# A change to a kernel

A Trainium2 kernel in Tile. Each change is traced through the code before it is run; then its result is given, and at the end why.

## The inputs

From the reference program:

~~~python
D_MODEL = 2048
BATCH = 1
SEQ = 256
DEPTH = 1
N_HEADS = 16
QK_NOPE_DIM = 128
ROPE_DIM = 64
V_HEAD_DIM = 128
Q_LORA_RANK = 512
KV_LORA_RANK = 512
MLA_WIDTH = N_HEADS * V_HEAD_DIM
CONV_WIDTH = D_MODEL
CONV_K = 3
ROPE_THETA = 10000.0
RMS_EPS = 1e-6
BLOCK_Q = 128
IN_SPLIT = [
    Q_LORA_RANK,
    KV_LORA_RANK,
    ROPE_DIM,
    MLA_WIDTH,
    CONV_WIDTH,
    CONV_WIDTH,
    CONV_WIDTH,
    CONV_WIDTH,
    D_MODEL,
    D_MODEL,
]
IN_TOTAL = sum(IN_SPLIT)
kernel_name = "hybrid_mla_shortconv_gated_merge"
_drawn_inputs = setup_inputs
def setup_inputs(seed: int = 0) -> dict:
    key = jax.random.key(seed)
    ks = jax.random.split(key, 16)
    f32 = jnp.float32
    def w(k, shape, fan_in):
        return jax.random.normal(k, shape, f32) * (fan_in ** -0.5)
    def gain(k, n):
        return 1.0 + 0.02 * jax.random.normal(k, (n,), f32)
    x = jax.random.normal(ks[0], (BATCH, SEQ, D_MODEL), f32)
    start = jax.random.randint(ks[1], (BATCH, 1), 0, 1024, dtype=jnp.int32)
    positions = start + jnp.arange(SEQ, dtype=jnp.int32)[None, :]
    return {
        "x": x,
        "positions": positions,
        "pre_norm_g": gain(ks[2], D_MODEL),
        "w_in": w(ks[3], (D_MODEL, IN_TOTAL), D_MODEL),
        "q_a_norm_g": gain(ks[4], Q_LORA_RANK),
        "w_q_b": w(ks[5], (Q_LORA_RANK, N_HEADS * (QK_NOPE_DIM + ROPE_DIM)), Q_LORA_RANK),
        "kv_a_norm_g": gain(ks[6], KV_LORA_RANK),
        "w_kv_b": w(ks[7], (KV_LORA_RANK, N_HEADS * (QK_NOPE_DIM + V_HEAD_DIM)), KV_LORA_RANK),
        "conv_w": w(ks[8], (CONV_K, CONV_WIDTH), CONV_K),
        "w_o_mla": w(ks[9], (MLA_WIDTH, D_MODEL), MLA_WIDTH),
        "w_o_conv": w(ks[10], (CONV_WIDTH, D_MODEL), CONV_WIDTH),
        "w_out": w(ks[11], (D_MODEL, D_MODEL), D_MODEL),
        "post_norm_g": gain(ks[12], D_MODEL),
    }
def setup_inputs(seed=0):
    import zlib
    import numpy as np
    out = dict(_drawn_inputs(seed))
    spreads = {}
    factors = {'q_a_norm_g': 8.0, 'kv_a_norm_g': 8.0, 'post_norm_g': 4.103}
    for name, (base, spread) in spreads.items():
        noise = np.random.default_rng([zlib.crc32(name.encode()), seed]).standard_normal(out[name].shape)
        drawn = base * np.exp(spread * noise) if base else spread * noise
        out[name] = __import__('jax').numpy.asarray(drawn.astype(out[name].dtype))
    for name, factor in factors.items():
        out[name] = (out[name] * factor).astype(out[name].dtype)
    return out
~~~

## The kernel

This version passes the check below. Parts that the changes do not touch are left out, as marked.

~~~python
import math
from contextlib import ExitStack
import numpy as np
import concourse.bass as bass
import concourse.tile as tile
from concourse import mybir
from concourse._compat import with_exitstack
from concourse.masks import make_causal_mask, make_identity
F32 = mybir.dt.float32
F32R = mybir.dt.float32r
I32 = mybir.dt.int32
AF = mybir.ActivationFunctionType
ALU = mybir.AluOpType
PSUM = bass.MemoryType.PSUM
P = 128
S = 256
NT = S // P
D = 2048
KD = D // P
H = 16
DN = 128
DR = 64
DV = 128
R = 512
KR = R // P
HG = 2
NG = H // HG
HV = 4
NV = H // HV
EPS = 1e-6
SCALE = 1.0 / math.sqrt(DN + DR)
MASKED = -3e38
UNIT = 2048
LINE = 32
HALF = UNIT // 2
SQ = S // 4
XW = S + R
PAIRS = KD // 2
FAST = (0, 3, 5, 7)
PV = {}
# ... lines 41 to 47 left out
PV_N = _at
def _two_pi():
    from fractions import Fraction
    return Fraction("6.28318530717958647692528676655900576839433879875021164195")
def _parts_exact(bits, n):
    from fractions import Fraction
    x = _two_pi()
    out = []
    for _ in range(n):
        e = math.frexp(float(x))[1]
        q = Fraction(2) ** (e - bits)
        c = (x / q).__floor__() * q
        out.append(float(c))
        x -= c
    return out
FINE = _parts_exact(9, 7)
COARSE = _parts_exact(16, 3)
_terms = [(2.0**29 * c, 0, c) for c in FINE] + [(2.0**14 * c, 1, c) for c in FINE]
TERMS = [(w, c) for m, w, c in sorted(_terms, reverse=True) if m > 2.0**-29]
@with_exitstack
def tile_layer(ctx: ExitStack, tc: tile.TileContext, xw, w0, xb, x, pos, pvec, post_g, wc, wz, wcv, wkr, wqk, wqr, wv, cwr, wd, wp, wo, out):
    nc = tc.nc
    def matmul(*a, **kw):
        return tc.keep_in_program_order(nc.tensor.matmul(*a, **kw))
    const = ctx.enter_context(tc.tile_pool(name="const", bufs=1))
    top = ctx.enter_context(tc.tile_pool(name="top", bufs=1, side="right"))
    ssq = top.tile([P, NT, LINE // 2], F32, name="ssq")
    part = top.tile([P, LINE], F32, name="part")[:, :NT]
    row_s = [top.tile([P, LINE], F32, name=f"fss{t}")[:, :1] for t in range(NT)]
    row_r = [top.tile([P, LINE], F32, name=f"frr{t}")[:, :1] for t in range(NT)]
    ident = top.tile([P, P], F32, name="ident")
    top.tile([P, 184 - P], F32, name="top_pad")
    wpool = ctx.enter_context(tc.tile_pool(name="wpool", bufs=1))
    psum = ctx.enter_context(tc.tile_pool(name="psum", bufs=1, space=PSUM))
    dram = ctx.enter_context(tc.tile_pool(name="dram", bufs=1, space=bass.MemoryType.DRAM))
    plan = []
    def add(ap, width=UNIT):
        plan.append((ap, width))
        return len(plan) - 1
    u_qa = [add(xw[i - 3] if i > 2 else None, 2 * XW) for i in range(KD // 2)]
    u_ckv = [add(wc[k]) for k in range(4)]
    u_kr = add(wkr, HALF)
# ... lines 90 to 103 left out
    for i, j in order:
        if i == "z":
            u_gate[j // 4][j % 4] = add(wz[j // 4, j % 4])
        elif i in ("a", "r", "v"):
            u_grp[i, j] = add({"a": wqk, "r": wqr, "v": wv}[i][j], R if i == "r" else UNIT)
        else:
            u_head[i][j] = add(wcv[i, j])
    pair_order = {(n, c): list(range(PAIRS)) for n in range(4) for c in range(2)}
    pair_order[0, 0] = [1, 2, 4, 0, 6, 3, 5, 7]
    for b in ((1, 0), (1, 1)):
        pair_order[b] = [0, 1, 3, 2, 5, 4, 7, 6]
    pair_order[3, 0] = [0, 1, 3, 4, 2, 6, 5, 7]
    pair_order[3, 1] = [0, 1, 3, 4, 2, 6, 5, 7]
    fast = {(n, c): FAST[: {(0, 0): 2, (0, 1): 3}.get((n, c), 4)] for n in range(2) for c in range(2)}
    fast.update({(2, 0): (4, 6), (2, 1): (4, 6, 2), (3, 0): (2, 5), (3, 1): (2, 5)})
    u_d, seven = {}, set()
    for n in range(4):
        for c in range(2):
            for k in pair_order[n, c]:
                u_d[n, c, k] = add(wd[n, c, k])
                if k in fast[n, c]:
                    seven.add(u_d[n, c, k])
    out_fast = (3, 5, 7)
    u_pair, u_out = {}, {}
    out_order = [f"p{k}" for k in range(PAIRS)] + [f"c{k}" for k in range(4)]
    for kind, k in out_order:
        k = int(k)
        if kind == "p":
            u_pair[k] = add(wp[k])
        else:
            u_out[2, k] = add(wo[0, k])
    seven.update(u_pair[k] for k in out_fast)
    u_out.update({(3, kk): add(wo[1, kk]) for kk in range(4)})
    raws, splits, early = {}, {}, {}
    pinned = {"on": False}
    between_halves = {}
    done = {"raw": 0, "split": 0}
    def load_raw(i):
        ap, w = plan[i]
        t = early.get(i)
        if t is None:
            t = wpool.tile([P, UNIT], F32, name=f"raw{i}", tag="raw", bufs=3)
        if i == 0:
            pieces = [(S, XW, w0), (XW, 2 * XW, xb[0])]
        elif i in (1, 2):
            pieces = [(j * XW, (j + 1) * XW, xb[2 * i - 1 + j]) for j in range(2)]
        else:
            pieces = [(0, w, ap)]
        for a, b, piece in pieces:
            nc.sync.dma_start(out=t[:, a:b], in_=piece)
        raws[i] = t
        if i == u_qa[5]:
            tc.keep_in_program_order(nc.sync.dma_start(out=tables_pi, in_=pos))
        if i == u_ckv[1]:
            tc.keep_in_program_order(nc.sync.dma_start(out=x_tok, in_=x))
    def split_unit(i):
        t, w = raws.pop(i), plan[i][1]
        parts, close = [], None
        if i == u_kr:
            t = t[:, :w].rearrange("p (k c) -> p k c", k=KD)
            for h in range(2):
                both = wpool.tile([P, HALF], F32R, name=f"whi{i}_{h}", tag="whi", bufs=5)
                both = both[:, :].rearrange("p (k j c) -> p k j c", k=KD // 2, j=2)
                ks = slice(h * KD // 2, (h + 1) * KD // 2)
                split_act(both[:, :, 0], both[:, :, 1], t[:, ks])
                parts.append(both.rearrange("p k j c -> p k (j c)"))
            splits[i] = parts
            return
        if i <= u_qa[-1]:
            hi, lo = (wpool.tile([P, HALF], F32R, name=f"{o}{i}", tag=o, bufs=5) for o in ("whi", "wlo"))
            for j in range(2):
                k, o = 2 * i + j, j * XW
                src = x_first if k == 0 else t[:, o : o + S]
                split_scaled(x_both, src, k)
                split_act(hi[:, j * R : (j + 1) * R], lo[:, j * R : (j + 1) * R], t[:, o + S : o + XW], True)
            splits[i] = [(hi, lo)]
            return
        if i in seven:
            splits[i] = split_seven(i, t)
            return
        for h in range(0, w, HALF):
            n = min(HALF, w - h)
            if u_out[3, 0] <= i < u_out[3, 3]:
                pool = op if i == u_out[3, 2] else op_w
                hi, lo = (pool.tile([P, HALF], F32R, name=f"w{o}{i}_{h}") for o in ("hi", "lo"))
            else:
                hi = wpool.tile([P, HALF], F32R, name=f"whi{i}_{h}", tag="whi", bufs=5)
                lo = wpool.tile([P, HALF], F32R, name=f"wlo{i}_{h}", tag="wlo", bufs=5)
            split_act(hi[:, :n], lo[:, :n], t[:, h : h + n], i == u_head[0][1], i in (u_grp["r", 0], u_grp["v", 0], u_head[0][0]))
            parts.append((hi, lo))
            if not h and i in between_halves:
                close = between_halves.pop(i)()
        if close is not None:
            close()
        splits[i] = parts
    def split_seven(i, t):
        hi, lo = (wpool.tile([P, HALF], F32R, name=f"{o}{i}", tag=o, bufs=5) for o in ("whi", "wlo"))
        hi2, lo2 = part_hi(f"ph{i}"), part_lo(f"pl{i}")
        ta, tb = (sums(f"ts{i}_{j}") for j in range(2))
        ha, hb = (sums_hi(f"th{i}_{j}") for j in range(2))
        la, lb = (sums_lo(f"tl{i}_{j}") for j in range(2))
        plus = lambda o, a, b: in_order(nc.vector.tensor_tensor(o, a, b, op=ALU.add))
        two = lambda a: a.rearrange("p (j c) -> p j c", j=2)
        def blocks():
            split_act(hi[:, :], lo[:, :], t[:, :HALF])
            split_act(hi2[:, :], lo2[:, :], t[:, HALF : 3 * R])
        if pinned["on"]:
            blocks()
        plus(two(ta[:, :]), two(t[:, :HALF]), t[:, 3 * R :].unsqueeze(1).to_broadcast([P, 2, R]))
        plus(tb[:, :R], ta[:, :R], t[:, R:HALF])
        plus(tb[:, R:], tb[:, :R], t[:, HALF : 3 * R])
        if not pinned["on"]:
            blocks()
        split_act(ha[:, :], la[:, :], ta[:, :])
        split_act(hb[:, :], lb[:, :], tb[:, :])
        f = lambda a: (a[:, :R], a[:, R:])
        (b11, b22), (t1, t3), (t2, t4) = (list(zip(f(h), f(l))) for h, l in ((hi, lo), (ha, la), (hb, lb)))
        return {"b11": b11, "b22": b22, "b21": (hi2[:, :], lo2[:, :]), "t1": t1, "t2": t2, "t3": t3, "t4": t4}
    def ahead(i, raw=3, split=1):
        while done["raw"] < min(i + raw, len(plan)):
            load_raw(done["raw"])
            done["raw"] += 1
        while done["split"] < min(i + 1 + split, len(plan)):
            while done["raw"] <= done["split"]:
                load_raw(done["raw"])
                done["raw"] += 1
            split_unit(done["split"])
            done["split"] += 1
    def take(i):
        ahead(i)
        parts = splits.pop(i)
        if i in seven:
            return parts
        def piece(j, n):
            o = j * n
            h, o = o // HALF, o % HALF
            return parts[h][0][:, o : o + n], parts[h][1][:, o : o + n]
        return piece
    def bank(name, tag="mm", bufs=4):
        return psum.tile([P, 512], F32, name=name, tag=tag, bufs=bufs)
    def product(ps, a, b, first, last):
        (ah, al), (bh, bl) = a, b
        matmul(ps, ah, bh, start=first, stop=False)
        matmul(ps, ah, bl, start=False, stop=False)
        matmul(ps, al, bh, start=False, stop=last)
    def first_parts(blocks):
        for ps, w, both, first, _ in blocks:
            matmul(ps[:, :], w[0], both, start=first, stop=False)
    def second_parts(blocks):
        for ps, w, both, _, last in blocks:
            matmul(ps[:, :S], w[1], both[:, :S], start=False, stop=last)
    def in_order(i):
        return tc.keep_in_program_order(i) if pinned["on"] else i
    def split_act(hi, lo, src, keep=False, later=False):
        a = nc.scalar.activation(hi, src, AF.Copy)
        b = nc.vector.tensor_tensor(lo, src, hi.bitcast(F32), op=ALU.subtract)
        if keep or pinned["on"]:
            tc.keep_in_program_order(a)
        if keep or later or pinned["on"]:
            tc.keep_in_program_order(b)
    pv = const.tile([P, -(-PV_N // LINE) * LINE + S], F32, name="pv")
    nc.scalar.dma_start(out=pv[:, :], in_=pvec)
    x_first = pv[:, -(-PV_N // LINE) * LINE :]
    def col(name, k=0):
        o, _ = PV[name]
        return pv[:, o + k : o + k + 1]
    mhalf = const.tile([P, 1], F32, name="mhalf")
    nc.gpsimd.memset(mhalf[:, :], -0.5)
    hpi = const.tile([P, 1], F32, name="hpi")
    nc.gpsimd.memset(hpi[:, :], math.pi / 2)
    warm = const.tile([P, 1], F32, name="warm")
    nc.scalar.activation(warm[:, :], mhalf[:, :], AF.Sigmoid)
    idle = bank("idle", tag="st", bufs=1)
    one = nc.const_aps.tensor(1.0, [P, P], F32)
    for _ in range(8):
        matmul(idle[:, :P], one, one, start=True, stop=True)
    const.tile([P, LINE - 8 + 112], F32, name="const_pad")
    low = const.tile([P, HALF], F32, name="low", tag="low", bufs=1)
    cos_t, sin_t, r_x = (low[:, i * S : (i + 1) * S] for i in range(3))
    r_both = const.tile([P, LINE], F32, name="r_both")
    nc.gpsimd.memset(r_both[:, :], 0.0)
    r_col, r_sq = r_both[:, :NT], r_both[:, NT : 2 * NT]
    main = ctx.enter_context(ExitStack())
    hp = main.enter_context(tc.tile_pool(name="hp", bufs=1))
    x_both = hp.tile([P, KD, 2 * S], F32R, name="x_both")
    mix = {k: hp.tile([P, 2, 4 * P], F32R, name=f"mix{k}") for k in FAST[:2]}
    qa_parts = [hp.tile([P, 2, 2 * S], F32R, name=f"qa{i}", tag=f"qa{i}", bufs=1) for i in range(2)]
    cstack, astack = (main.enter_context(ExitStack()) for _ in range(2))
    cv_pool = cstack.enter_context(tc.tile_pool(name="cv_pool", bufs=1, side="right"))
    cv_f = cv_pool.tile([P, KD, S], F32, name="cv_f")
    at_pool = astack.enter_context(tc.tile_pool(name="at_pool", bufs=1, side="right"))
    at_f = at_pool.tile([P, H, S], F32, name="at_f")
    lstack, bstack = (main.enter_context(ExitStack()) for _ in range(2))
    lp = lstack.enter_context(tc.tile_pool(name="lp", bufs=1, side="right"))
    bp = bstack.enter_context(tc.tile_pool(name="bp", bufs=1, side="right"))
    ckv_both = bp.tile([P, KR, 2 * S], F32R, name="ckv")
    def qa(k):
        return qa_parts[k // 2][:, k % 2]
    def ckv(k):
        return ckv_both[:, k]
    kr = bp.tile([P, 2, S], F32R, name="kr")
    mask = bp.tile([P, 3 * P], F32, name="mask")
    nc.gpsimd.memset(mask[:, :], 0.0)
    for o in (0, 2 * P):
        make_causal_mask(nc, mask[:, o : o + P], mask_val=MASKED)
    lat_f = {n: at_f[:, 4 * i : 4 * i + 4, :].rearrange("p (t k) s -> p t (k s)", t=NT) for i, n in enumerate(("qa", "ckv"))}
# ... lines 310 to 314 left out
    def temp(name, shape=(P, S), dt=F32, bufs=2, tag=None):
        tag, n = tag or name.rstrip("0123456789_"), shape[-1]
        if n % LINE == 0:
            return (lp if tag in ("cw", "mv1x", "mv2x") else bp).tile(list(shape), dt, name=name, tag=tag, bufs=bufs)
        return bp.tile([P, -(-n // LINE) * LINE], dt, name=name, tag=tag, bufs=bufs)[:, :n]
    def turned(src, via, n, far=None, queue=nc.gpsimd):
# ... lines 321 to 323 left out
        if far is None:
            far = dram.tile([P, P * n], F32, name="far", tag=f"far{n}", bufs=4)[:, :]
        def go():
            f = far.rearrange("(q y) (i m) -> i y q m", q=4, i=4)
            for i in range(4):
                m = via[32 * i : 32 * i + 32, :].rearrange("y (q m) -> y q m", q=4)
                tc.keep_in_program_order(queue.dma_start(out=f[i], in_=m))
        def come(dst):
            tc.keep_in_program_order(queue.dma_start(out=dst, in_=far))
        return go, come
    def by_rows(t, n):
        return t.rearrange("p (i k x) -> p k i x", i=4, k=n)
    def quarters(t):
        return t.rearrange("p k (i x) -> p k i x", i=4)
    def split_scaled(dst, src, k):
        if k < 2:
            a = nc.vector.tensor_scalar(dst[:, k, :S], src, col("pre_g", k), None, op0=ALU.mult)
        else:
            a = nc.scalar.activation(dst[:, k, :S], src, AF.Copy, scale=col("pre_g", k))
        tc.keep_in_program_order(a)
        tc.keep_in_program_order(
            nc.vector.scalar_tensor_tensor(
                dst[:, k, S:], src, col("pre_g", k), dst[:, k, :S].bitcast(F32), op0=ALU.mult, op1=ALU.subtract
            )
        )
    def squares(name, chunks):
        ss = temp(f"ss_{name}", (P, NT), tag="rms_s")
        for t, (src, junk) in enumerate(chunks):
            a = nc.scalar.activation(junk, src, AF.Square, accum_out=ss[:, t : t + 1])
            if name == "x":
                tc.keep_in_program_order(a)
        return ss
    def inverse_root(r, v):
        tc.keep_in_program_order(
            nc.gpsimd.tensor_tensor(r, v, mhalf[:, :].to_broadcast([P, NT]), op=ALU.pow)
        )
    def input_norm():
# ... lines 361 to 368 left out
        far = dram.tile([NT, S // NT], F32, name="far_r")
# ... lines 370 to 377 left out
    def whole(dst, ps):
        t = temp("half")
        nc.scalar.activation(t[:, :], ps[:, S:], AF.Copy)
        nc.vector.tensor_tensor(dst, ps[:, :S], t[:, :], op=ALU.add)
    def rows(dst):
        tc.keep_in_program_order(nc.vector.tensor_tensor(dst, dst, r_x[:, :], op=ALU.mult))
    tables_pi = temp("ta_i", (P, SQ), I32, 1)
    def tables():
        pi = tables_pi
        y, n1, n2, r = (temp(f"ta_{n}", (P, SQ), bufs=1) for n in "ymnr")
        def scale(*a, **kw):
            tc.keep_in_program_order(nc.gpsimd.tensor_scalar(*a, **kw))
        def minus(*a):
            tc.keep_in_program_order(nc.gpsimd.tensor_tensor(*a, op=ALU.subtract))
        tc.keep_in_program_order(nc.gpsimd.tensor_copy(y[:, :], pi[:, :]))
        scale(r[:, :], y[:, :], col("freq"), None, op0=ALU.mult)
        def less(r, n, c):
            scale(y[:, :], n[:, :], c, None, op0=ALU.mult)
            minus(r[:, :], r[:, :], y[:, :])
        inv = 1.0 / (2.0 * math.pi)
        big, small = 1.5 * 2.0**38, 1.5 * 2.0**23
        scale(y[:, :], r[:, :], inv, None, op0=ALU.mult)
        scale(n1[:, :], y[:, :], big, big, op0=ALU.add, op1=ALU.subtract)
        minus(n2[:, :], y[:, :], n1[:, :])
# ... lines 402 to 404 left out
        scale(n1[:, :], r[:, :], inv, small, op0=ALU.mult, op1=ALU.add)
        scale(n1[:, :], n1[:, :], small, None, op0=ALU.subtract)
        for c in COARSE:
            less(r, n1, c)
# ... lines 409 to 421 left out
        tc.keep_in_program_order(
            nc.vector.tensor_scalar(sin_t[:, :], sin_t[:, :], col("sign"), None, op0=ALU.mult)
        )
        yield
    def rope(src, dst, keep=False):
        a, b = temp("rp_a", bufs=1), temp("rp_b", bufs=1)
        first = nc.vector.tensor_tensor(a[:, :], src, cos_t[:, :], op=ALU.mult)
        if keep:
            tc.keep_in_program_order(first)
        for q in range(4):
            i, o = slice(32 * q, 32 * q + 32), slice(32 * (q ^ 1), 32 * (q ^ 1) + 32)
            nc.vector.tensor_tensor(b[o, :], src[i, :], sin_t[i, :], op=ALU.mult)
        nc.vector.tensor_tensor(dst, a[:, :], b[:, :], op=ALU.add)
    def latent_products(pss, k, w, wk):
        cols = [x_both[:, k, o : o + P] for o in (0, P, S, S + P)]
        wh, wl_ = w(wk, R)
        for i, ws, first, last in ((0, wh, True, False), (2, wh, False, False), (0, wl_, False, True)):
            for t in range(NT):
                matmul(
                    pss[t][:, :], cols[i + t], ws, start=first and k == 0, stop=last and k == KD - 1
                )
    def latent_norm(name, pss, then=None):
# ... lines 444 to 446 left out
        nc.vector.scalar_tensor_tensor(v[:, :], ss[:, :], 1.0 / R, r_sq[:, :], op0=ALU.mult, op1=ALU.mult)
        nc.vector.tensor_scalar(v[:, :], v[:, :], EPS, None, op0=ALU.add)
        inverse_root(r[:, :], v[:, :])
        if then:
            then()
        nc.vector.tensor_tensor(r[:, :], r[:, :], r_col[:, :], op=ALU.mult)
        far = dram.tile([P, NT * R], F32, name=f"far_{name}")
# ... lines 454 to 460 left out
    def latent_split(name, both, g):
        f = lat_f[name].rearrange("p t (i k x) -> p k t i x", i=4, k=KR)
        for k in range(KR):
            hi, lo = (both(k)[:, o : o + S].rearrange("p (t i x) -> p t i x", t=NT, i=4) for o in (0, S))
            tc.keep_in_program_order(nc.scalar.activation(hi, f[:, k], AF.Copy, scale=col(g, k)))
            tc.keep_in_program_order(
                nc.vector.scalar_tensor_tensor(lo, f[:, k], col(g, k), hi.bitcast(F32), op0=ALU.mult, op1=ALU.subtract)
            )
# ... lines 469 to 488 left out
    ahead(u_kr)
    w = splits.pop(u_kr)
    ps = bank("kr")
    for k in range(KD):
# ... lines 493 to 499 left out
    def key_rope():
        rows(kr_f)
        rope(kr_f, kr_f, True)
        split_act(kr[:, 0, :], kr[:, 1, :], kr_f)
    def pair(name, shape, bufs=1):
        return [temp(f"{name}_{n}", shape, F32R, bufs, tag=f"{name}_{n}") for n in ("hi", "lo")]
# ... lines 506 to 513 left out
        def rest():
            second_parts(blocks)
            for ps in pss:
                f = temp("f")
                whole(f[:, :], ps)
                yield f
        return rest
    def group_a(g, together=False):
        w = take(u_grp["a", g])
        q = narrow([f"qn{g}_{j}" for j in range(HG)], w, 0, qa)
        keys = lambda: narrow([f"kn{g}_{j}" for j in range(HG)], w, HG, ckv)
        k = keys() if together else None
        yield
        qn, kn = pair("qn", (P, HG, S)), temp("kn", (P, 2, HG, S), F32R, 1)
# ... lines 528 to 536 left out
    def group_r(g):
        kw = {} if g else {"tag": "cv", "bufs": 2}
        rest = narrow([f"qr{g}"], take(u_grp["r", g]), 0, qa, **kw)
        yield
        qr = temp("qr", (P, HG, S), F32R)
        (f,) = rest()
        rope(f[:, :], f[:, :])
        for j in range(HG):
            own, other = (slice(DR * i, DR * i + DR) for i in (j, 1 - j))
            split_act(qr[own, j, :], qr[other, j, :], f[own, :], g == 0)
        groups["r", g] = qr
    def group_v(v):
        vv = pair("vv", (P, NT, HV * DV))
        w = take(u_grp["v", v])
        for t in range(NT):
            ps = bank(f"vv{v}_{t}")
            for k in range(KR):
                c = [ckv(k)[:, o + t * P : o + (t + 1) * P] for o in (0, S)]
                product(ps[:, :], c, w(k, HV * DV), k == 0, k == KR - 1)
            split_act(vv[0][:, t, :], vv[1][:, t, :], ps[:, :], v == 0)
        groups["v", v] = vv
        yield
    def mixed(dst, blocks, raw):
        mix_raw(blocks, raw)
        split_act(dst[:, 0, :], dst[:, 1, :], raw)
    def mix_raw(blocks, raw):
        (a11, a21), (a12, a22) = blocks
        m7, m5, m6, m3 = (
            raw[:, j * P : (j + 1) * P].rearrange("p (i x) -> p i x", i=a11.shape[1]) if len(a11.shape) == 3 else raw[:, j * P : (j + 1) * P]
            for j in range(4)
        )
        minus = lambda o, a, b: in_order(nc.vector.tensor_tensor(o, a, b, op=ALU.subtract))
        minus(m7, a21, a11)
        minus(m5, a21, a22)
        minus(m6, a11, m5)
        minus(m3, a12, m6)
    def mixed_x(dst, k, rows, raw):
        xs = [rows(j) for j in range(2)]
        for j, x in enumerate(xs):
            h, l = (x_both[:, 2 * k + j, o : o + S].bitcast(F32) for o in (0, S))
            nc.vector.tensor_tensor(x, h, l, op=ALU.add)
        mixed(dst, [[x[:, t * P : (t + 1) * P] for t in range(NT)] for x in xs], raw)
    def make(i, j, *more):
        return {"a": group_a, "r": group_r, "v": group_v}[i](j, *more)
    def finish_all(*steps):
        for g in steps:
            for _ in g:
                pass
    def scores(h):
# ... lines 586 to 590 left out
        o = sc[:, :S].rearrange("p (i k) -> p i k", i=2)
        mm(o, qn[0][:, j, t0], kn[:, :, j, :P], start=True, stop=False)
        mm(sc[:, :P], qn[1][:, j, t0], kn[:, 0, j, :P], start=False, stop=False)
        mm(o, qr[:, j, t0], kr[:, :, :P], start=False, stop=True)
        o = sc[:, S:]
        product(o, [a[:, j, t1] for a in qn], [kn[:, i, j, :] for i in range(2)], True, False)
        for i in range(2):
            mm(o, qr[:, j, t1], kr[:, i, :], start=False, stop=i == 1)
        return lambda behind: softmax(h, sc, behind)
    def softmax(h, sc, behind):
# ... lines 601 to 612 left out
        for t in range(NT):
            o = slice(t * P, (2 * t + 1) * P)
            nc.vector.reduce_max(mx[:, t : t + 1], p[:, o], axis=mybir.AxisListType.X)
        nc.vector.tensor_scalar(nb[:, :], mx[:, :], -SCALE, None, op0=ALU.mult)
        for t in range(NT):
            o = slice(t * P, (2 * t + 1) * P)
# ... lines 619 to 623 left out
        for t in range(NT):
            o = slice(t * P, (2 * t + 1) * P)
            nc.vector.tensor_scalar(p[:, o], p[:, o], rs[:, t : t + 1], None, op0=ALU.mult)
        go, come = turned(p[:, :], temp("via", (P, 3 * P), bufs=1), 3)
        go()
        return p, lambda: come(p[:, :])
    def turn(p):
        pt = temp("pt", (P, 2, 3 * P), F32R, 1)
        hi, lo = (pt[:, j : j + 1, :].rearrange("p o (k q) -> p (o k) q", k=3) for j in range(2))
        split_act(quarters(hi), quarters(lo), by_rows(p[:, :], 3), True)
        return pt
    def values(h, pt):
# ... lines 636 to 640 left out
        mm = matmul
        mm(both, vv[0][:, 0, vs], pt[:, :, :S], start=True, stop=False)
        yield
        mm(o[:, :S], vv[1][:, 0, vs], pt[:, 0, :S], start=False, stop=False)
        mm(o[:, P:S], vv[1][:, 1, vs], pt[:, 0, S:], start=False, stop=False)
        mm(both[:, :, P:], vv[0][:, 1, vs], pt[:, :, S:], start=False, stop=True)
        at = at_t[:, h // HV, :, :].rearrange("p t (i k x) -> p t i k x", i=4, k=HV)[:, :, :, j, :]
        f = temp("f")
# ... lines 649 to 652 left out
    def quarter(pss, w, i):
        for t in range(NT):
            for k4 in range(4):
                k = 4 * i + k4
                a = [x_both[:, k, o + t * P : o + (t + 1) * P] for o in (0, S)]
                product(pss[t][:, :], a, w(k4, 512), k == 0, k == KD - 1)
    def gates(v, i):
        if i == 0:
            z_ps["now"] = [bank(f"z{v}_{t}") for t in range(NT)]
        quarter(z_ps["now"], take(u_gate[v][i]), i)
    def gates_done(v):
        for t in range(NT):
            ps, g, r = z_ps["now"][t], at_t[:, v, t, :], r_col[:, t : t + 1]
            nc.scalar.activation(g, ps[:, :], AF.Sigmoid, scale=r)
            now = nc.vector.scalar_tensor_tensor(g, ps[:, :], r, g, op0=ALU.mult, op1=ALU.mult)
            if v == 0:
                tc.keep_in_program_order(now)
    def gates_turn(v, t):
        g = at_t[:, v, t, :]
        go, come = turned(g, temp("cw", (P, 512), bufs=2), 4)
        go()
        return lambda: come(g)
    cv_t = cv_f[:, :, :].rearrange("p (j t k) s -> p j t (k s)", j=4, t=NT)
    cv_ps = {}
    def channels(h, i):
        if i == 0:
            cv_ps["now"] = [bank(f"cv{h}_{t}", tag="cv", bufs=2) for t in range(NT)]
        quarter(cv_ps["now"], take(u_head[h][i]), i)
        if i == 3:
            channels_done(*divmod(h, 4))
    def channels_done(j, n):
        for t in range(NT):
            ps, r = cv_ps["now"][t], r_col[:, t : t + 1]
            w, u = cv_w[:, t, :], cv_t[:, j, t, :]
            if n == 0:
                nc.scalar.activation(u, ps[:, :], AF.Copy, scale=r)
            elif n == 1:
                nc.vector.scalar_tensor_tensor(u, ps[:, :], r, u, op0=ALU.mult, op1=ALU.mult)
            elif n == 2:
                nc.scalar.activation(w, ps[:, :], AF.Copy, scale=r)
            else:
# ... lines 694 to 697 left out
    def channels_join(j, t):
        u, w = cv_t[:, j, t, :], cv_w[:, t, :]
        nc.vector.tensor_tensor(u, u, w, op=ALU.mult)
        via = temp("cw", (P, 512), bufs=2) if t else temp("mv2", (P, 512), bufs=1, tag="mv2x")
        go, come = turned(u, via, 4)
        go()
        return lambda: come(u)
    def taps(j, t):
        u, parts = cv_t[:, j, t, :], []
        def bring(dst, src):
            tc.keep_in_program_order(nc.gpsimd.dma_start(out=dst, in_=src))
# ... lines 709 to 716 left out
        def tap(d):
            cw = temp("cw", (P, 512), bufs=2)
            bring(cw[:, :], cwr[2 - d : 3 - d, 512 * j : 512 * (j + 1)].to_broadcast([P, 512]))
            return cw
        def join(dst, a, b, op):
            tc.keep_in_program_order(nc.vector.tensor_tensor(dst, a, b, op=op))
# ... lines 723 to 732 left out
    cv_w = bp.tile([P, NT, 512], F32, name="cv_w")
    tap, coming, ps_by_head = None, [], {}
    def arrive():
        coming.pop(0)()
    def score(h, later=False):
        made_here = scores(h)
        def rest():
            ps_by_head[h], come = made_here(later)
            coming.append(come)
        return rest if later else rest()
    for h in range(H):
        v, at = divmod(h, HV)
        if at == 0:
            for i in range(4):
                gates(v, i)
                if v == 0 and i == 0:
                    ckv_come()
                elif v == 0 and i == 1:
                    next(table_parts)
                    key_rope()
                elif v == 0 and i == 2:
                    latent_split("qa", qa, "q_g")
                elif v and i == 0:
                    arrive()
                elif v and i == 1:
                    pt = turn(ps_by_head.pop(h - 1))
                    next(tap)
                elif v and i == 2:
                    o = values(h - 1, pt)
                    next(o)
# ... lines 763 to 779 left out
        if h == 0:
            score(h)
        if at in (1, 3) and h < H - 1:
            arrive()
        if at == 0:
# ... lines 785 to 789 left out
        else:
            pt = turn(ps_by_head.pop(h - 1))
        if h == H - 2:
            score(h + 1)
        if h == 3 * HV + 1:
            mix[FAST[2]] = const.tile([P, 2, 4 * P], F32R, name=f"mix{FAST[2]}", tag="low", bufs=1)
        if v and at == 1:
            k = FAST[v - 1]
            mixed_x(mix[k], k, lambda j: temp("f")[:, :], temp("cw", (P, 512), bufs=2)[:, :])
        if h == H - 2:
            k = FAST[3]
            mix[k] = hp.tile([P, 2, 4 * P], F32R, name=f"mix{k}", tag="qa0", bufs=1)
# ... lines 802 to 810 left out
        for g in steps:
            next(g)
        if not at:
            arrive()
            if v:
                coming.append(channels_join(v - 1, 0))
        ahead_by_one = at in (0, 2) and h < H - 2
        if ahead_by_one:
            rest = score(h + 1, later=True)
        finish_all(*steps[::-1])
        if h == H - 1:
            pt = turn(ps_by_head.pop(h))
        channels(h, 3)
        if ahead_by_one:
            rest()
        if at == 2 or h == H - 1:
            next(tap)
        while len(coming) > ahead_by_one and h < H - 1:
            arrive()
        if h == H - 1:
# ... lines 831 to 833 left out
        if at == 1:
            tap = taps(v, 1)
            next(tap)
        elif at == 3 and h + 1 < H or h == H - 2:
            tap = taps(v, 0)
            next(tap)
    coming.append(channels_join(3, 0))
    while coming:
        arrive()
    bstack.close()
    spool = ctx.enter_context(ExitStack())
    sp = spool.enter_context(tc.tile_pool(name="sp", bufs=1))
    def ring(tag, dt, size=HALF, bufs=2):
        return lambda name: sp.tile([P, size], dt, name=name, tag=tag, bufs=bufs)
    sums, sums_hi, sums_lo = (ring(tag, dt) for tag, dt in (("ts", F32), ("th", F32R), ("tl", F32R)))
    for r in (sums, sums_hi):
        r("home")
    gate = [[None] * NT for _ in range(2)]
    def gate_tile(n, t):
        gate[n][t] = sp.tile([P, D], F32, name=f"g{n}_{t}")
# ... lines 854 to 859 left out
    def at_place(k):
        return x_both, k
    cv_first, cv_stack = {}, main.enter_context(ExitStack())
    def cv_place(k):
        return (cv_first["area"], k) if k < 8 else (x_both, k - 8)
    def m_place(k):
        return x_both, (k + 8) % KD
    def part_of(place):
        def part(k, t):
            area, k = place(k)
            return tuple(area[:, k, o + t * P : o + (t + 1) * P] for o in (0, S))
        return part
    x_part, cv_part, m_part = part_of(at_place), part_of(cv_place), part_of(m_place)
    def split_turned(src, place, c, t):
        area, k = place(4 * c)
        hi, lo = (area[:, k : k + 4, o + t * P : o + (t + 1) * P] for o in (0, S))
        split_act(quarters(hi), quarters(lo), by_rows(src, 4), True)
    def split_group(place, src, c):
        for t in range(NT):
            split_turned(src[:, c, t, :], place, c, t)
    def mixed_turned(dst, src, k, later=False):
        c, k = divmod(k, 2)
        rows = [by_rows(src(c, t), 4) for t in range(NT)]
        raw = const.tile([P, HALF], F32, name=f"xm{c}{k}", tag="low", bufs=1)[:, : 4 * P]
        mix_raw([[x[:, 2 * k + j] for x in rows] for j in range(2)], raw)
        close = lambda: split_act(dst[:, 0, :], dst[:, 1, :], raw)
        return close if later else close()
    def columns(c, j):
        return slice((2 * c + j) * R, (2 * c + j + 1) * R)
    def block(n, c, part, mix, between, outs=None):
        small = [("st", 1), ("o", 1), ("cv", 2), ("cv", 2)]
        homes = {False: [("mm", 4)] * 4, True: small}
        sums_at = n < 2 or c == 1
        q = {}
        for at, names in ((not sums_at, ("p2", "q3", "q4", "d22")), (sums_at, ("p1", "q5", "q7", "q6"))):
            for name, (tag, bufs) in zip(names, homes[at]):
                q[name] = bank(f"{name}_{n}{c}", tag=tag, bufs=bufs)
# ... lines 897 to 900 left out
            if k in quick:
                for name, a, b in (
                    ("p1", part(2 * k, 0), "b11"), ("q5", mix_part(k, 1), "t1"), ("q7", mix_part(k, 0), "t3"),
                    ("q6", mix_part(k, 2), "t2"), ("p2", part(2 * k + 1, 0), "b21"), ("q3", mix_part(k, 3), "b22"),
                    ("q4", part(2 * k + 1, 1), "t4"),
                ):
                    calls.append((k, name, a, b))
            else:
                for name, t, j in (("p2", 0, 0), ("q3", 0, 1), ("q4", 1, 0), ("d22", 1, 1)):
                    for i in range(2):
                        calls.append((k, name, part(2 * k + i, t), {(0, 0): 0, (1, 1): 1, (1, 0): 2, (0, 1): 3}[i, j]))
        firsts, lasts = {}, {}
        for at, (k, name, a, b) in enumerate(calls):
            firsts.setdefault(name, at)
            lasts[name] = at
        tt = lambda o, a, b, op=ALU.add: nc.vector.tensor_tensor(o, a, b, op=op)
        def first_sums(outs):
            ev = hp.tile([P, 2 * R], F32, name=f"ev_{n}{c}", tag="qa1", bufs=1)
            t_a, t_b = ev[:, :R], ev[:, R:]
            if outs is None:
                more = const.tile([P, HALF], F32, name=f"more_{n}{c}", tag="low", bufs=1)
                outs = [[t_a, t_b], [more[:, :R], more[:, R:]]]
            (o11, o12), (o21, o22) = outs
            nc.scalar.activation(t_a, q["p1"][:, :], AF.Copy)
            tt(t_b, q["q6"][:, :], t_a, ALU.subtract)
            tt(o21, q["q7"][:, :], t_b)
            tt(o12, q["q5"][:, :], t_b)
            tt(o22, q["q5"][:, :], o21)
            return outs, t_a
        at = 0
        for i, k in enumerate(order):
            w = take(u_d[n, c, k])
            if i == max(order.index(f) for f in quick) + 1:
                outs, t_a = first_sums(outs)
                (o11, o12), (o21, o22) = outs
            between(i)
            while at < len(calls) and calls[at][0] == k:
                _, name, a, b = calls[at]
                product(q[name][:, :], a, w[b] if k in quick else w(b, R), firsts[name] == at, lasts[name] == at)
                at += 1
        ends = {
            (0, 0): lambda: tt(o11, q["p2"][:, :], t_a),
            (1, 0): lambda: tt(o21, q["q4"][:, :], o21, ALU.subtract),
            (0, 1): lambda: tt(o12, q["q3"][:, :], o12),
            (1, 1): lambda: tt(o22, q["d22"][:, :], o22),
        }
        if n == 3:
            return outs, ends
        for end in ends.values():
            end()
        return outs
    def features(c):
        for t in range(NT):
            split_turned(gate[0][t][:, c * R : (c + 1) * R], m_place, c, t)
    make_identity(nc, ident[:, :])
    for n in range(2):
        if n:
            lstack.close()
            last_gate = spool.enter_context(tc.tile_pool(name="last_gate", bufs=1))
            gate[1][1] = last_gate.tile([P, D], F32, name="g1_1")
        for c in range(2):
            def between(i):
                if n == c == 1 and i in (2, 4, 6):
                    split_group(at_place, at_t, i // 2 - 1)
            outs = [[gate[n][t][:, columns(c, j)] for j in range(2)] for t in range(NT)]
            block(n, c, x_part, mix, between, outs)
            for t in range(NT):
                for o in outs[t]:
                    nc.scalar.activation(o, o, AF.Sigmoid, scale=r_col[:, t : t + 1])
    later = []
    def gated():
        if later:
            g, o = later.pop(0)
            nc.vector.tensor_tensor(g, o, g, op=ALU.mult)
    def between(c, i):
        gated()
        if c == 0 and i in (1, 2):
            if i == 1:
                split_group(at_place, at_t, 3)
            for k in fast[2, 1][2 * i - 2 : 2 * i]:
                mixed_turned(mix_at[k], lambda c, t: at_t[:, c, t, :], k)
        elif (c, i) == (0, 3):
            astack.close()
            cv_first["area"] = cv_stack.enter_context(tc.tile_pool(name="cv_first", bufs=1, side="right")).tile(
                [P, KD // 2, 2 * S], F32R, name="cv_first"
            )
        if (c, i) in ((0, 4), (0, 6), (1, 3), (1, 5)):
            split_group(cv_place, cv_t, {(0, 4): 0, (0, 6): 1, (1, 3): 2, (1, 5): 3}[c, i])
    quarters_of = [(t, j) for t in range(NT) for j in range(2)]
    mix_at = dict(zip(fast[2, 1], (mix[k] for k in FAST[:2])))
    mix_at[fast[2, 1][2]] = hp.tile([P, 2, 4 * P], F32R, name="mix_at", tag="qa0", bufs=1)
    for c in range(2):
        q = block(2, c, x_part, mix_at, lambda i: between(c, i))
        later += [(gate[0][t][:, columns(c, j)], q[t][j]) for t in (1, 0) for j in range(2)]
    def between(c, i):
        gated()
        if c == 0 and i in (2, 3):
            mixed_turned(mix_cv[fast[3, 0][i - 2]], lambda c, t: cv_t[:, c, t, :], fast[3, 0][i - 2])
        elif c and i in (4, 5):
            features(i - 4)
        elif c and i == 6:
            mix_of(out_fast[0])
    mix_cv = dict(zip(fast[3, 0], (mix[k] for k in FAST)))
    mix_m = dict(zip(out_fast, [hp.tile([P, 2, 4 * P], F32R, name="mix_m", tag="qa0", bufs=1)] + [mix[k] for k in FAST]))
    def mix_of(k):
        return mixed_turned(mix_m[k], lambda c, t: gate[0][t][:, c * R : (c + 1) * R], k, k != out_fast[0])
    for c in range(2):
        q, finals = block(3, c, cv_part, mix_cv, lambda i: between(c, i))
        pinned["on"] = c == 1
        for j in range(2):
            steps = []
            for t in range(NT):
                if c and j:
                    ahead(u_pair[t])
                m, y = (gate[i][t][:, columns(c, j)] for i in range(2))
                in_order(finals[t, j]())
                in_order(nc.vector.tensor_tensor(y, q[t][j], y, op=ALU.mult))
                in_order(nc.vector.tensor_tensor(m, m, y, op=ALU.add))
                steps.append((turned(m, y, 4), m))
                steps[-1][0][0]()
            for (_, come), m in steps:
                come(m)
    cv_stack.close()
    cstack.close()
    ends = ctx.enter_context(tc.tile_pool(name="ends", bufs=1, side="right"))
    xr = ends.tile([P, NT, D], F32, name="xr")
    gb = ends.tile([P, D], F32, name="gb")
    ends_in = {
        ("p", 6): (gb[:, :], post_g.to_broadcast([P, D])),
        ("c", 2): (xr[:, 0], x[:, 0]),
        ("c", 3): (xr[:, 1], x[:, 1]),
    }
    def out_product(ps, t, w, kk, ks=range(4)):
        for k4 in ks:
            k = 4 * kk + k4
            product(ps[:, :], m_part(k, t), w(k4, 512), k == 0, k == KD - 1)
    pair_banks = {
        tj: bank(f"pair{tj[0]}{tj[1]}", tag=tag, bufs=2 if tag == "cv" else 1)
        for tj, tag in zip(quarters_of, ("st", "o", "cv", "cv"))
    }
    block_of = {(0, 0): 0, (1, 1): 1, (1, 0): 2, (0, 1): 3}
    def pair_products(k, w):
        by_half = sorted(((t, j, i) for t, j in pair_banks for i in range(2)), key=lambda b: (k > 0 and block_of[b[2], b[1]] > 1))
        for n, (t, j, i) in enumerate(by_half):
            stop = (t, j) == (1, 1) and k == PAIRS - 2 and all(b[:2] != (1, 1) for b in by_half[n + 1 :])
            product(pair_banks[t, j][:, :], m_part(2 * k + i, t), w(block_of[i, j], R), k == i == 0, stop)
    sum_banks = {}
    def pair_by_seven(k, w):
        if not sum_banks:
            sum_banks.update({name: bank(f"{name}_out") for name in ("p1", "q6", "q5", "q7")})
        part = lambda j: tuple(mix_m[k][:, o, j * P : (j + 1) * P] for o in range(2))
        first, last = k == out_fast[0], k == out_fast[-1]
        product(sum_banks["p1"][:, :], m_part(2 * k, 0), w["b11"], first, last)
        product(pair_banks[0, 0][:, :], m_part(2 * k + 1, 0), w["b21"], False, last)
        product(pair_banks[0, 1][:, :], part(3), w["b22"], False, last)
        for name, a, b in (("q5", part(1), "t1"), ("q7", part(0), "t3"), ("q6", part(2), "t2")):
            product(sum_banks[name][:, :], a, w[b], first, last)
        product(pair_banks[1, 0][:, :], m_part(2 * k + 1, 1), w["t4"], False, last)
    tt = lambda o, a, b, op=ALU.add: nc.vector.tensor_tensor(o, a, b, op=op)
    def out_block(c, t, ps):
        cs = slice(512 * c, 512 * c + 512)
        junk = op.tile([P, 512], F32, name=f"junk{c}_{t}", tag="junk", bufs=2)
        in_order(nc.scalar.activation(junk[:, :], ps[:, :], AF.Square, accum_out=ssq[:, t, c : c + 1]))
        if c == 3 and t:
            return ps
        og_now = nc.vector.tensor_tensor(og[:, t, cs], ps[:, :], gb[:, cs], op=ALU.mult)
        if c == 3 or pinned["on"]:
            tc.keep_in_program_order(og_now)
    for kind, k in out_order:
        k = int(k)
        if (kind, k) in ends_in:
            dst, src = ends_in[kind, k]
            tc.keep_in_program_order(nc.scalar.dma_start(out=dst, in_=src))
        if (kind, k) == ("c", 3):
            spool.close()
            op_w = ctx.enter_context(tc.tile_pool(name="op_w", bufs=1, side="right"))
            op = ctx.enter_context(tc.tile_pool(name="op", bufs=1))
            og = op.tile([P, NT, D], F32, name="og")
        if kind == "p":
            if k in (3, 5):
                features((k + 1) // 2)
                between_halves[u_pair[k + 1]] = lambda k=k: mix_of(k + 2)
            w = take(u_pair[k])
            (pair_by_seven if k in out_fast else pair_products)(k, w)
            continue
        if k == 0:
            ev = hp.tile([P, HALF], F32, name="ev_out", tag="qa1", bufs=1)
            more = const.tile([P, HALF], F32, name="more_out", tag="low", bufs=1)
            pair_out = dict(zip(quarters_of, (e[:, o : o + R] for e in (ev, more) for o in (0, R))))
            t_a, t_b, o21, o22 = pair_out.values()
            in_order(nc.scalar.activation(t_a, sum_banks["p1"][:, :], AF.Copy))
            in_order(tt(t_b, sum_banks["q6"][:, :], t_a, ALU.subtract))
        w = take(u_out[2, k])
        if k == 0:
            in_order(tt(o21, sum_banks["q7"][:, :], t_b))
            in_order(tt(t_b, sum_banks["q5"][:, :], t_b))
            in_order(tt(o22, sum_banks["q5"][:, :], o21))
            third_ps = [bank(f"out2_{t}") for t in range(NT)]
        elif k == 1:
            for tj, o in pair_out.items():
                in_order(tt(o, pair_banks[tj][:, :], o, ALU.subtract if tj == (1, 0) else ALU.add))
        elif k == 3:
            for (t, c), o in pair_out.items():
                out_block(c, t, o)
            pinned["on"] = False
        for ks in ((0, 1), (2, 3)):
            for t in range(NT):
                out_product(third_ps[t], t, w, k, ks)
    last = []
    def row_norm(t):
        ss, rr = row_s[t], row_r[t]
        nc.scalar.activation(ss[:, :], ssq[:, t, 3:4], AF.Sqrt, scale=1.0 / D, bias=part[:, t : t + 1])
        tc.keep_in_program_order(nc.vector.reciprocal(rr[:, :], ss[:, :]))
        return rr
    def normed(t, a, b, rr):
        cs = slice(a, b)
        r = nc.vector.scalar_tensor_tensor(
            og[:, t, cs], og[:, t, cs], rr[:, 0:1], xr[:, t, cs], op0=ALU.mult, op1=ALU.add
        )
        tc.keep_in_program_order(r)
    def store(t, a, b, src):
        tc.keep_in_program_order(nc.sync.dma_start(out=out[t * P : (t + 1) * P, a:b], in_=src))
    def finish(t):
        rr = row_norm(t)
        for a, b in ((0, 256), (256, 512), (512, 1024), (1024, 1536), (1536, 2048)):
            normed(t, a, b, rr)
            store(t, a, b, og[:, t, a:b])
    def finish_by_two(t, ps):
        fins = [bank(f"fin{i}", tag=tag, bufs=2 if tag == "cv" else 1)[:, :S] for i, tag in enumerate(("st", "o", "cv"))]
        cuts = [(512 + S * i, 512 + S * (i + 1)) for i in range(3)]
        for fin, (a, b) in zip(fins, cuts):
            matmul(fin, ident[:, :], xr[:, t, a:b], start=True, stop=False)
        def weighted(a, b):
            r = nc.vector.tensor_tensor(og[:, t, 1536 + a : 1536 + b], ps[:, a:b], gb[:, 1536 + a : 1536 + b], op=ALU.mult)
            tc.keep_in_program_order(r)
        weighted(0, 256)
        rr = row_norm(t)
        dg = op.tile([P, P], F32, name="dg")
        tc.keep_in_program_order(nc.scalar.activation(dg[:, :], ident[:, :], AF.Copy, scale=rr[:, 0:1]))
        o = op.tile([P, 768], F32, name="o_fin")
        for i, (fin, (a, b)) in enumerate(zip(fins, cuts)):
            matmul(fin, dg[:, :], og[:, t, a:b], start=False, stop=True)
            tc.keep_in_program_order(nc.scalar.activation(o[:, S * i : S * (i + 1)], fin, AF.Copy))
        normed(t, 0, 512, rr)
        store(t, 0, 512, og[:, t, :512])
        normed(t, 1280, 1536, rr)
        weighted(256, 512)
        store(t, 512, 1024, o[:, :512])
        normed(t, 1536, 2048, rr)
        store(t, 1280, 2048, og[:, t, 1280:])
        store(t, 1024, 1280, o[:, 512:])
    for t in range(NT):
        out_block(2, t, third_ps[t])
    nc.vector.reduce_sum(part[:, :], ssq[:, :, :3], axis=mybir.AxisListType.X)
    nc.vector.tensor_scalar(part[:, :], part[:, :], 1.0 / D, EPS, op0=ALU.mult, op1=ALU.add)
    pss = [bank(f"out3_{t}") for t in range(NT)]
    for t in range(NT):
        for kk in range(4):
            if t == 0:
                last.append(take(u_out[3, kk]))
            if t == 0 and kk < 2:
                for ks in ((0, 1), (2, 3)):
                    for u in range(NT):
                        out_product(pss[u], u, last[kk], kk, ks)
            elif kk > 1:
                out_product(pss[t], t, last[kk], kk)
        ps = out_block(3, t, pss[t])
        finish_by_two(t, ps) if t else finish(t)
def _cols(w):
    k, n = w.shape
    return np.ascontiguousarray(
        w.reshape(k // P, P, n // P, P).transpose(2, 1, 0, 3)
    ).reshape(n // P, P, k)
def _feat(v):
    return v.reshape(-1, P).T
def kernel(x, positions, pre_norm_g, w_in, q_a_norm_g, w_q_b, kv_a_norm_g, w_kv_b,
           conv_w, w_o_mla, w_o_conv, w_out, post_norm_g):
    import concourse.bacc as bacc
    from concourse.bass_utils import run_bass_kernel_spmd
    arr = lambda a: np.asarray(a)
    x, w_in, w_q_b, w_kv_b = arr(x), arr(w_in), arr(w_q_b), arr(w_kv_b)
    conv_w, w_o_mla, w_o_conv, w_out = arr(conv_w), arr(w_o_mla), arr(w_o_conv), arr(w_out)
# ... lines 1183 to 1190 left out
    def grouped(w):
        w = _cols(np.ascontiguousarray(w).reshape(R, -1)).reshape(NG, -1, P, R)
        return np.ascontiguousarray(w.transpose(0, 2, 1, 3)).reshape(NG, P, -1)
# ... lines 1194 to 1196 left out
    def in_pairs(w):
        q = w.reshape(PAIRS, 2, P, 2, 2, R).transpose(3, 0, 2, 1, 4, 5)
        return np.stack([q[..., i, j, :] for i, j in ((0, 0), (1, 1), (1, 0), (0, 1))], axis=-2).reshape(2, PAIRS, P, UNIT)
    freq = (10000.0 ** (-np.arange(0, DR, 2) / DR)).astype(np.float32)
    pv = np.zeros((P, PV_N), np.float32)
    cols = {
        "pre_g": _feat(arr(pre_norm_g)), "q_g": _feat(arr(q_a_norm_g)), "kv_g": _feat(arr(kv_a_norm_g)),
        "freq": np.tile(freq, 4)[:, None],
        "sign": np.repeat(np.array([1, -1, 1, -1], np.float32), 32)[:, None],
    }
    for name, (o, n) in PV.items():
# ... lines 1208 to 1235 left out
    for name, a in arrays.items():
        ins[f"{name}_dram"] = a
        args.append(
            nc.dram_tensor(f"{name}_dram", a.shape, mybir.dt.from_np(a.dtype), kind="ExternalInput").ap()
        )
    args.append(nc.dram_tensor("out_dram", (S, D), F32, kind="ExternalOutput").ap())
    with tile.TileContext(nc, schedule_with_timeline_sim=True) as tc:
        tile_layer(tc, *args)
    r = run_bass_kernel_spmd(nc, [ins], core_ids=[0])
    return r.results[0]["out_dram"].reshape(1, S, D)
~~~

## The check

Each version is built for the chip and then run in the instruction-level simulator with its race detector on. The run must end, and the outputs must be finite and agree with the reference within bounds. A version can fail by a data race, a semaphore race, a deadlock, NaN or inf, wrong values, a read of memory that it has not written, or a refusal by the build. The simulator fills memory that was never written with NaN and refuses most reads of bytes that still belong to an earlier tile. Tile gives a tile its slot at its first write; tiles of one tag take their slots in the order in which the code first writes them, while other ready work may be reordered; a deadlock over slots is found when the kernel is built.

## Change 1, to the kernel above

~~~diff
--- before.py
+++ after.py
@@ -205,7 +205,10 @@
         plus = lambda o, a, b: in_order(nc.vector.tensor_tensor(o, a, b, op=ALU.add))
         two = lambda a: a.rearrange("p (j c) -> p j c", j=2)
         def blocks():
+            close = between_halves.pop(i)() if i in between_halves else None
             split_act(hi[:, :], lo[:, :], t[:, :HALF])
+            if close is not None:
+                close()
             split_act(hi2[:, :], lo2[:, :], t[:, HALF : 3 * R])
         if pinned["on"]:
             blocks()
@@ -998,12 +1001,11 @@
             mixed_turned(mix_cv[fast[3, 0][i - 2]], lambda c, t: cv_t[:, c, t, :], fast[3, 0][i - 2])
         elif c and i in (4, 5):
             features(i - 4)
-        elif c and i == 6:
-            mix_of(out_fast[0])
     mix_cv = dict(zip(fast[3, 0], (mix[k] for k in FAST)))
     mix_m = dict(zip(out_fast, [hp.tile([P, 2, 4 * P], F32R, name="mix_m", tag="qa0", bufs=1)] + [mix[k] for k in FAST]))
     def mix_of(k):
-        return mixed_turned(mix_m[k], lambda c, t: gate[0][t][:, c * R : (c + 1) * R], k, k != out_fast[0])
+        return mixed_turned(mix_m[k], lambda c, t: gate[0][t][:, c * R : (c + 1) * R], k, True)
+    between_halves.update({u_pair[k - (k > 3)]: lambda k=k: mix_of(k) for k in out_fast})
     for c in range(2):
         q, finals = block(3, c, cv_part, mix_cv, lambda i: between(c, i))
         pinned["on"] = c == 1
@@ -1079,7 +1081,6 @@
         if kind == "p":
             if k in (3, 5):
                 features((k + 1) // 2)
-                between_halves[u_pair[k + 1]] = lambda k=k: mix_of(k + 2)
             w = take(u_pair[k])
             (pair_by_seven if k in out_fast else pair_products)(k, w)
             continue
~~~

### Trace

1. The hunks in order.
 - `split_seven.blocks()` now pops `between_halves[i]` if present, runs it before the first `split_act`, and runs its close between the two `split_act` calls. It touches tag "low" raw, a mix tile, and the tags "whi"/"wlo" around them.
 - `between(c, i)` of block 3 loses `mix_of(out_fast[0])` at c=1, i=6.
 - `mix_of` always passes `later=True`. A dict fills `between_halves` for k = 3, 5, 7 before block 3.
 - The output loop no longer registers callbacks at k=3 and k=5.

2. Keys: `u_pair[k - (k > 3)]` gives 3→`u_pair[3]`, 5→`u_pair[4]`, 7→`u_pair[6]`. `seven` holds `u_pair[3]`, `u_pair[5]`, `u_pair[7]`. The first key therefore goes through `split_seven`, the other two through the ordinary half loop, where `if not h and i in between_halves` pops them. The default `k=k` binds each k, so every callback is reached and none is popped by two paths.

3. When is each unit split? `take(i)` calls `ahead(i)`, which splits through i+1. The last `take` of block (3,1), i=7, splits `u_pair[0]`. In the c=1, j=1 loop, `ahead(u_pair[0])` splits `u_pair[1]` and `ahead(u_pair[1])` splits `u_pair[2]`. The takes for k=0 and k=1 split nothing new. `take(u_pair[2])` splits `u_pair[3]`, so `mix_of(3)` runs there. `pair_by_seven(3, ...)` reads `mix_m[3]` only after `take(u_pair[3])`. The tile is written one iteration ahead of its first read.

4. Does early registration move `mix_of(5)` or `mix_of(7)` ahead of their data? `take(u_pair[3])` splits `u_pair[4]`, and `take(u_pair[5])` splits `u_pair[6]`. These are the points where the old registrations took effect, as each was made just before that `take`. Sources are `gate[0]` columns c=2 and c=3, brought back by `come(m)` at c=1, j=0 and j=1, before the output loop. Nothing moves.

5. Source of `mix_of(3)`: `divmod(3, 2)` = (1, 1), so `gate[0][t][:, 512:1024]`. Those are `columns(0, 1)`, rewritten by the merge and by `come(m)` in the c=0 trip. The c=1 trip writes columns 1024 to 2047 of m and y only. `features(1)` only reads columns 512:1024. `spool.close()` comes at ("c", 3), much later. The bytes are the ones the old call read.

6. Slot of tag "low", one buffer. Formerly xm11 was written at i=6, before `more_31` at i=7, since max index of (2, 5) in the order is 6 and `first_sums` runs at 7. Now the order is `more_31`, xm11, xm21, xm31, `more_out`. Does xm11 wait on something behind it? `more_31` holds o21 and o22; their last readers are the `q[t][j]` multiplies in the j loop, all issued before `take(u_pair[2])`. xm11's readers are the `split_act` in its own close, ahead of xm21's first write at `take(u_pair[3])`. xm31 is finished before `more_out` at ("c", 0). No cycle.

7. Slot of "qa0": `mix[7]`, then `mix_at`, then `mix_m`, whose first write now comes later. `mix_at`'s readers are the block 2 products. No further "qa0" tile follows, so the delay holds nobody up. k=5 and k=7 write `mix[0]` and `mix[3]`, last read by block (3,1), long issued by then.

8. Pinning: `pinned["on"]` is True from c=1 until ("c", 3), so `blocks()` runs first in `split_seven`. VectorE order is four mix subtracts, lo, mix lo, lo2, then the sums; ScalarE order is hi, mix hi, hi2. The mix hi copy needs raw, whose subtracts need only gate data and the freed "low". The first lo waits on hi, which needs only the weight load and a "whi" slot. Program order on each engine agrees with these dependencies. Slots of "whi", "wlo" and the part rings keep their request order, as the callback takes none of them.

9. Values: `mix_raw` yields the same m7, m5, m6, m3 from rows `x[:, 2 * k + j]`, and the close splits them into `dst[:, 0]` and `dst[:, 1]`, exactly as the immediate form did. Operands are SBUF tiles starting at partition 0, legal for both engines. Is a close dropped? `blocks()` calls it when it is not None, and the half loop calls its own at the end.

10. Left-out lines 897-900 in `block` set up order and quick; the printed uses fix the index reasoning. The riskiest new access is xm11 written into "low" after `more_31`. It is closed by the multiplies `in_order(nc.vector.tensor_tensor(y, q[t][j], y, op=ALU.mult))`, which come earlier in program order. No fault was found; the forecast is that it passes.

Verdict before the run: it passes the check (chance of passing: 90 in 100).

### Result

The version passed the check.

## Why change 1 passed

A near version deadlocked:

~~~text
DeadlockException: Deadlock detected!
Tile raw182_8486 (needed by I-8487, InstDMACopy from kernel.py::153) is waiting for a slot of tag 'raw' of pool 'wpool' (bufs=3); all of that tag's slots are held by raw179_8329, raw180_8348, raw181_8435.
Tile xm11_8354 (needed by I-8355, InstTensorTensor from kernel.py::568) is waiting for a slot of tag 'low' of pool 'const' (bufs=1); all of that tag's slots are held by more_31_8279.
If the tiles on a line above must be live at the same time, raise bufs= for their tag or give some of them another tag.
  line 1240, in kernel: with tile.TileContext(nc, schedule_with_timeline_sim=True) as tc:
~~~

From that version to this one:

~~~diff
--- before.py
+++ after.py
@@ -206,5 +206,8 @@
         two = lambda a: a.rearrange("p (j c) -> p j c", j=2)
         def blocks():
+            close = between_halves.pop(i)() if i in between_halves else None
             split_act(hi[:, :], lo[:, :], t[:, :HALF])
+            if close is not None:
+                close()
             split_act(hi2[:, :], lo2[:, :], t[:, HALF : 3 * R])
         if pinned["on"]:
@@ -1003,5 +1006,5 @@
     def mix_of(k):
         return mixed_turned(mix_m[k], lambda c, t: gate[0][t][:, c * R : (c + 1) * R], k, True)
-    between_halves.update({u_pair[k - 1]: lambda k=k: mix_of(k) for k in out_fast})
+    between_halves.update({u_pair[k - (k > 3)]: lambda k=k: mix_of(k) for k in out_fast})
     for c in range(2):
         q, finals = block(3, c, cv_part, mix_cv, lambda i: between(c, i))
~~~

The risk is tag `low`, which has one buffer. Until the last merge step it holds `more_31`, whose halves are o21 and o22, and xm11 must take the slot next.

The near version used the key `u_pair[k - 1]`, so k=3 fell on `u_pair[2]`. That unit is split by `ahead(u_pair[t])` at c=1, j=1, t=1. This comes before `in_order(finals[t, j]())` and `in_order(nc.vector.tensor_tensor(y, q[t][j], y, op=ALU.mult))` read o22. With `pinned["on"]` true, the mix subtracts stand ahead of those reads in VectorE's program order, and they wait for a slot that only those reads free. The message names xm11 waiting for `low`, held by more_31. The stalled split also keeps raw slots, hence the raw182 line.

`u_pair[k - (k > 3)]` gives `u_pair[3]`, which is first split by `take(u_pair[2])` in the output loop, after every read of `more_31`. Since `u_pair[3]` is in `seven`, it never reaches the half loop, so the pop in `blocks()` is needed to run the callback.

The message gives the slot rule; the code gives the order.

On a chip. No chip run of this version is shown, and a pass in the simulator leaves that open.

The trace in hindsight. The forecast was right. Steps 3 and 6 decided it together: `u_pair[2]` is split inside the merge loop, `u_pair[3]` only at `take(u_pair[2])`, and the readers of `more_31` precede that. Step 6 left unsaid that one unit earlier would put xm11 ahead of the reads of o22; the near run shows this. The pass settles the slot doubts of steps 6 and 7 and the pinned order of step 8 for the build and the simulator. Step 10 names left-out lines in `block`, but the order and quick set follow from `pair_order` and `fast`, which are printed.

To carry over. When a callback that writes a one-buffer tag is tied to a prefetch unit, find the call that first splits that unit, and check that under pinned program order every access to the slot's present tile, read or write, is issued before it.
